# A change to a kernel

A Trainium2 kernel in Tile. Each change is traced through the code before it is run; then its result is given, and at the end why.

## The inputs

From the reference program:

~~~python
D_MODEL = 1024
BATCH = 1
SEQ = 512
DEPTH = 2
N_MIXERS = 2
RMS_EPS = 1e-6
GM_CHUNK = 128
GM_WIDTH = 2 * D_MODEL
GM_GROUPS = 8
GM_GROUP_DIM = GM_WIDTH // GM_GROUPS
RET_QK_DIM = 256
RET_HEADS = D_MODEL // RET_QK_DIM
RET_V_DIM = 2 * D_MODEL // RET_HEADS
RET_CHUNK = 128
ROPE_BASE = 10000.0
D_FF = 4 * D_MODEL
N_A = (DEPTH + 1) // 2
N_B = DEPTH // 2
kernel_name = "hybrid_gmlp_retention_trunk"
_drawn_inputs = setup_inputs
def setup_inputs(seed: int = 0) -> dict:
    key = jax.random.key(seed)
    ks = jax.random.split(key, 16)
    f32 = jnp.float32
    nrm = lambda k, shape, scale: jax.random.normal(k, shape, f32) * scale
    return {
        "x": nrm(ks[0], (BATCH, SEQ, D_MODEL), 1.0),
        "norm_mix_g": 1.0 + nrm(ks[1], (DEPTH, D_MODEL), 0.02),
        "norm_ffn_g": 1.0 + nrm(ks[2], (DEPTH, D_MODEL), 0.02),
        "a_w_in": nrm(ks[3], (N_A, D_MODEL, 2 * GM_WIDTH), D_MODEL ** -0.5),
        "a_b_in": nrm(ks[4], (N_A, 2 * GM_WIDTH), 0.02),
        "a_v_norm_g": 1.0 + nrm(ks[5], (N_A, GM_WIDTH), 0.02),
        "a_w_s": nrm(ks[6], (N_A, GM_GROUPS, GM_CHUNK, GM_CHUNK), GM_CHUNK ** -0.5),
        "a_b_s": 1.0 + nrm(ks[7], (N_A, GM_GROUPS, GM_CHUNK), 0.02),
        "a_w_out": nrm(ks[8], (N_A, GM_WIDTH, D_MODEL), GM_WIDTH ** -0.5),
        "b_w_in": nrm(ks[9], (N_B, D_MODEL, 2 * RET_HEADS * (RET_QK_DIM + RET_V_DIM)), D_MODEL ** -0.5),
        "b_head_norm_g": 1.0 + nrm(ks[10], (N_B, RET_HEADS * RET_V_DIM), 0.02),
        "b_w_out": nrm(ks[11], (N_B, RET_HEADS * RET_V_DIM, D_MODEL), (RET_HEADS * RET_V_DIM) ** -0.5),
        "mlp_w1": nrm(ks[12], (DEPTH, D_MODEL, D_FF), D_MODEL ** -0.5),
        "mlp_w2": nrm(ks[13], (DEPTH, D_FF, D_MODEL), D_FF ** -0.5),
        "final_norm_g": 1.0 + nrm(ks[14], (D_MODEL,), 0.02),
    }
def setup_inputs(seed=0):
    import zlib
    import numpy as np
    out = dict(_drawn_inputs(seed))
    spreads = {}
    factors = {'a_b_in': 2.947,
     'a_v_norm_g': 16.573,
     'a_b_s': 18.127,
     'b_head_norm_g': 147.601,
     'final_norm_g': 23.462,
     'norm_ffn_g': 4.578}
    for name, (base, spread) in spreads.items():
        noise = np.random.default_rng([zlib.crc32(name.encode()), seed]).standard_normal(out[name].shape)
        drawn = base * np.exp(spread * noise) if base else spread * noise
        out[name] = __import__('jax').numpy.asarray(drawn.astype(out[name].dtype))
    for name, factor in factors.items():
        out[name] = (out[name] * factor).astype(out[name].dtype)
    return out
~~~

## The kernel

This version passes the check below. Parts that the changes do not touch are left out, as marked.

~~~python
from contextlib import ExitStack
import numpy as np
import concourse.bass as bass
import concourse.tile as tile
from concourse import mybir
from concourse.masks import make_identity
from concourse._compat import with_exitstack
F32 = mybir.dt.float32
F32R = mybir.dt.float32r
I32 = mybir.dt.int32
AF = mybir.ActivationFunctionType
ALU = mybir.AluOpType
PSUM = bass.MemoryType.PSUM
P = 128
T = 512
D = 1024
KD = D // P
NT = T // P
FF = 4096
GW = 2048
H = 4
DK = 256
DV = 512
EPS = 1e-6
GELU_C = 0.7978845608028654
GELU_K = 0.044715
# ... lines 27 to 37 stand in the diff
        raw = Raw(w[rows[0] : rows[1], c : c + 256].rearrange("(k p) n -> p k n", p=P))
        for i in range(2):
            out.append(Piece(raw, (slice(None), slice(None), slice(i * P, (i + 1) * P)), [P, 8, P]))
    return out
def pieces_t(w, rows, cols, parts=1):
    out = []
    for r in range(rows[0], rows[1], 512):
        raw = Raw(w[r : r + 512, cols[0] : cols[1]].rearrange("(k p) n -> p k n", p=P), parts)
        for i in range(2):
            out.append(Piece(raw, (slice(None), slice(2 * i, 2 * i + 2), slice(None)), [P, 2, 512]))
    return out
def pieces_o(w, rows, cols):
    out = []
    for c in range(cols[0], cols[1], 512):
        raw = Raw(w[rows[0] : rows[1], c : c + 512].rearrange("(k p) n -> p k n", p=P))
        for i in range(2):
            out.append(Piece(raw, (slice(None), slice(None), slice(i * 256, (i + 1) * 256)), [P, 4, 256]))
    return out
@with_exitstack
def trunk(ctx, tc, x, norm_mix_g, norm_ffn_g, a_w_in, a_b_in, a_v_norm_g, a_w_s, a_b_s, a_w_out,
          b_w_in, b_head_norm_g, b_w_out, mlp_w1, mlp_w2, final_norm_g, trig, decay, out):
    nc = tc.nc
# ... lines 60 to 70 stand in the diff
        return work.tile([P, T], F32, tag=tag, name=name, bufs=bufs)
    def zt(name):
        return tmp(name, "z", 4)
    def z2t(name):
        return tmp(name, "z2", 4)
    def acc(name):
        return psum.tile([P, 512], F32, tag="acc", name=name, bufs=6)
    def mis(name):
        return psum.tile([P, 512], F32, tag="mis", name=name, bufs=2)
    def f32(ap):
        return ap.bitcast(F32)
    ident = keep.tile([P, P], F32, name="ident")
    onesr = keep.tile([P, P], F32R, name="onesr")
    rows = keep.tile([P, P], F32, name="rows")
    rows2 = keep.tile([16, P], F32, name="rows2")
    gT = keep.tile([P, 80], F32, name="gT")
    wide = keep.tile([P, D], F32, name="wide")
    rbc, r2bc = wide[:, 0:T], wide[:, T:D]
    r4 = keep.tile([P, NT], F32, name="r4")
    rh4 = keep.tile([P, NT], F32, name="rh4")
    vgh = keep.tile([P, 16], F32, name="vgh")
    ssqv = keep.tile([P, NT, 4], F32, name="ssqv")
    rs4 = keep.tile([P, NT], F32, name="rs4")
    r2 = keep.tile([P, NT], F32, name="r2")
    ssf = keep.tile([P, NT, 2], F32, name="ssf")
    ms0 = keep.tile([P, NT], F32, name="ms0")
# ... lines 97 to 104 stand in the diff
        norm_mix_g.rearrange("l (k p) -> (l k) p", p=P),
        norm_ffn_g.rearrange("l (k p) -> (l k) p", p=P),
        a_v_norm_g.rearrange("l (k p) -> (l k) p", p=P),
        b_head_norm_g.rearrange("l (k p) -> (l k) p", p=P),
        a_b_in[0:1, 0:GW].rearrange("l (k p) -> (l k) p", p=P),
    ]
    nc.scalar.dma_start(out=rows2, in_=vecs[0])
    nc.scalar.copy(out=onesr, in_=rows)
    MIX, FFN, VG, HG, BU = 0, 16, 32, 48, 64
# ... lines 114 to 132 stand in the diff
                nc.gpsimd.dma_start(out=r.tile, in_=src, accum_op=ALU.add)
            pos["raw"] += 1
    def prep_tiles(i):
        p = order[i]
        p.hi = wts.tile(p.shape, F32R, tag="wH", name=f"wH{i}", bufs=4)
        p.lo = wts.tile(p.shape, F32R, tag="wL", name=f"wL{i}", bufs=3)
    def prep(upto, low=None):
# ... lines 140 to 155 stand in the diff
    def advance():
        for g in list(pending):
            if next(g, "end") == "end":
                pending.remove(g)
    def flush():
        while pending:
            advance()
    def refill():
        n = pos["done"]
        prep(n + (LOOK if n >= 4 else 1), n + (LOOK - 1 if n >= 4 else 1))
# ... lines 166 to 173 stand in the diff
    def mm3(ps, ah, al, bh, bl, start, stop, resumed=False):
        for i, (a, b) in enumerate(((ah, bh), (ah, bl), (al, bh))):
            nc.tensor.matmul(ps, lhsT=a, rhs=b, start=start and i == 0, stop=stop and i == 2, skip_group_check=resumed)
    state = {}
# ... lines 178 to 184 stand in the diff
    def squares(k, gcol):
        if k == 0:
            state["ssq"] = tmp(f"ssq{gcol}", "ssq", 1)
            nc.scalar.activation(state["ssq"], xT[k], AF.Square)
        else:
            sq = tmp(f"sq{gcol}_{k}", "sq")
            nc.scalar.activation(sq, xT[k], AF.Square)
            nc.gpsimd.tensor_tensor(out=state["ssq"], in0=state["ssq"], in1=sq, op=ALU.add)
    def rsqrt(dst, a, n, name):
        y, t = [work.tile([P, n], F32, tag=f"rs{i}_{n}", name=f"{name}_{i}", bufs=2) for i in range(2)]
        nc.vector.tensor_scalar(out=t.bitcast(I32), in0=a.bitcast(I32), scalar1=1, scalar2=None, op0=ALU.logical_shift_right)
        nc.vector.tensor_scalar(out=y.bitcast(I32), in0=t.bitcast(I32), scalar1=-1.0, scalar2=float(0x5F3759DF - (1 << 31)), op0=ALU.mult, op1=ALU.add)
        for i in range(3):
            nc.vector.tensor_mul(t, y, y)
            nc.vector.scalar_tensor_tensor(out=t, in0=t, scalar=0.5, in1=a, op0=ALU.mult, op1=ALU.mult)
            nc.vector.scalar_tensor_tensor(out=dst if i == 2 else y, in0=t, scalar=1.5, in1=y, op0=ALU.subtract, op1=ALU.mult)
# ... lines 201 to 205 left out
    def split(src, name, low=nc.vector):
        tag = "uz" if src.shape[1] == T else "small"
        hi, lo = [work.tile(list(src.shape), F32R, tag=tag, name=f"{name}_{i}", bufs=2) for i in range(2)]
        nc.scalar.copy(out=hi, in_=src)
        low.tensor_tensor(out=lo, in0=src, in1=f32(hi), op=ALU.subtract)
        return hi, lo
    def stats(ssq, dst, scale, name):
        hi, lo = split(ssq, f"st_{name}", nc.gpsimd)
        yield
        ps = mis(f"st_{name}")
        nc.tensor.matmul(ps, lhsT=onesr, rhs=hi, start=True, stop=False)
        nc.tensor.matmul(ps, lhsT=onesr, rhs=lo, start=False, stop=True)
        own = tmp(f"own_{name}", "uz")
        a = work.tile([P, NT], F32, tag="ms", name=f"ms_{name}", bufs=2)
        nc.vector.tensor_tensor(out=by_token(own), in0=by_token(ps), in1=diag_mask, op=ALU.mult)
# ... lines 221 to 226 left out
        for part in split(src, f"sp_{name}"):
# ... lines 228 to 231 left out
        ps = mis(f"bc_{name}")
        nc.tensor.matmul(ps, lhsT=onesr, rhs=d[0], start=True, stop=False)
        nc.tensor.matmul(ps, lhsT=onesr, rhs=d[1], start=False, stop=True)
        nc.scalar.copy(out=dst, in_=ps)
# ... lines 236 to 244 left out
    def mm_o(p, t, ps, bH, bL):
        ts = slice(t * P, (t + 1) * P)
        for k in range(4):
            mm3(ps, p.hi[:, k, ts], p.lo[:, k, ts], bH[:, k, :], bL[:, k, :], k == 0, k == 3)
    def feat(p, bufs, evac, name, behind=None, bank=acc):
        def run(p):
            ps = bank(name)
            mm_f(p, ps, *bufs(), range(8), 7)
            advance()
            refill()
            if behind:
                behind()
            launch(evac(ps))
        step(run, p)
    def feat_late(p, q, evacs, name):
        def run(p, q):
            pa, pb = acc(f"{name}a"), acc(f"{name}b")
            flush()
            for r, ps in ((p, pa), (q, pb)):
                mm_f(r, ps, hH, hL, range(7), 7)
            for r, ps in ((p, pa), (q, pb)):
                mm_f(r, ps, hH, hL, [7], 7)
            advance()
            refill()
            launch(evacs[0](pa))
            launch(evacs[1](pb))
        step(run, p, q)
    def tokens(plist, bufs, evac, name, behind=None, last=None):
        accs = {}
        behind = behind or {}
        def one(i):
            def run(p):
                if i == 0:
                    for n in range(NT):
                        accs[n] = acc(f"{name}_{n}")
                aH, aL = bufs()
                for n in range(NT):
                    s = slice(n * P, (n + 1) * P)
                    for k in range(2):
                        kk = 2 * i + k
                        mm3(accs[n], aH[kk][:, s], aL[kk][:, s], p.hi[:, k, :], p.lo[:, k, :], kk == 0, kk == 7)
                advance()
                refill()
                if i in behind:
                    behind[i]()
                if i == 3:
                    for n in range(NT):
                        launch(evac(n, accs[n]))
            return run
        for i, p in enumerate(plist[:2] if last else plist):
            step(one(i), p)
        if last:
            step(lambda *ps: last(bufs, accs, evac, *ps), *plist[2:])
    def hs():
        return hH, hL
    win = a_w_in[0]
    v_raw, gu, yH, yL, bx = {}, {}, {}, {}, {}
    xr2 = [big([P, 2, NT, 256], F32, f"xr{b}") for b in range(2)]
    xb = x.rearrange("o (n p) d -> p (o n) d", p=P)
    def load_x(b, h=None):
        s = slice(0, 256) if h is None else slice(h * P, (h + 1) * P)
        nc.sync.dma_start(out=xr2[b // 2][:, b % 2, :, s], in_=xb[:, :, b * 256 + s.start : b * 256 + s.stop])
    def load_a():
        bx["v"] = big([P, GW], F32, "bvb")
        nc.sync.dma_start(out=bx["v"], in_=a_b_in[0, GW : 2 * GW].partition_broadcast(P))
        bx["ws"] = big([P, 2, 8, P], F32, "ws")
        nc.sync.dma_start(out=bx["ws"][:, 0], in_=a_w_s[0].rearrange("g t s -> t g s"))
    def columns(src, lo, hi):
        n = hi - lo
        ps = mis(f"g_t{lo}")
        nc.tensor.transpose(ps[:, 0:n], src[0:n, :], ident[0:n, 0:n])
        nc.vector.tensor_copy(gT[:, lo:hi], ps[:, 0:n])
    def x_chunk(k, first=None):
        ps = (mis, acc)[k // 2 % 2](f"xt{k}")
# ... lines 319 to 324 stand in the diff
            first[1]()
            nc.vector.scalar_tensor_tensor(out=hL[k], in0=ps, scalar=g, in1=f32(hH[k]), op0=ALU.mult, op1=ALU.subtract)
            nc.scalar.copy(out=xT[k], in_=ps)
        else:
            nc.scalar.copy(out=xT[k], in_=ps)
            norm_split(k, MIX)
    def ws_prep():
        w = bx["ws"]
        for i in range(2):
            ps = mis(f"wst{i}")
            for g in range(4):
                nc.tensor.transpose(ps[:, g * P : (g + 1) * P], w[:, 0, 4 * i + g, :], ident)
            nc.scalar.copy(out=w[:, 1, 4 * i : 4 * i + 4, :], in_=ps.rearrange("p (g t) -> p g t", t=P))
# ... lines 338 to 340 left out
        nc.gpsimd.tensor_scalar(out=bsh, in0=bsh, scalar1=0.5, scalar2=None, op0=ALU.mult)
        nc.gpsimd.tensor_scalar(out=vgh, in0=gT[:, VG : VG + 16], scalar1=0.5, scalar2=None, op0=ALU.mult)
    def gelu2(dst, z, z2):
        nc.vector.scalar_tensor_tensor(out=z2, in0=z2, scalar=1.0 / GELU_K, in1=z, op0=ALU.add, op1=ALU.mult)
        nc.scalar.activation(z2, z2, AF.Tanh, scale=GELU_C * GELU_K)
        yield
        nc.vector.scalar_tensor_tensor(out=dst, in0=z2, scalar=1.0, in1=z, op0=ALU.add, op1=ALU.mult)
    def evac_v(j):
        def ev(n, ps):
            if n == 0:
                v_raw[j] = big([P, NT, 512], F32, f"v{j}")
            z, z2 = zt(f"vz{j}_{n}"), z2t(f"vs{j}_{n}")
            nc.vector.scalar_tensor_tensor(out=z, in0=ps, scalar=r4[:, n : n + 1], in1=bx["v"][:, j * 512 : (j + 1) * 512], op0=ALU.mult, op1=ALU.add)
            nc.scalar.activation(z2, z, AF.Square)
            yield
            yield from gelu2(v_raw[j][:, n, :], z, z2)
            nc.scalar.activation(z2, v_raw[j][:, n, :], AF.Square, accum_out=ssqv[:, n, j : j + 1])
        return ev
# ... lines 359 to 370 left out
    def evac_u(f):
        def ev(ps):
            j, c = f // 4, f % 4
            if c == 0:
                gu[j] = big([P, 4, T], F32, f"gu{j}")
            z, z2 = zt(f"uz{f}"), z2t(f"us{f}")
            nc.vector.tensor_mul(z, ps, rbc)
            nc.scalar.activation(z, z, AF.Identity, bias=gT[:, BU + f : BU + f + 1])
            nc.scalar.activation(z2, z, AF.Square)
            yield
            yield from gelu2(gu[j][:, c, :], z, z2)
        return ev
    def gate(f):
        j, c, g = f // 4, f % 4, f // 2
        ps = mis(f"sg{f}")
        for n in range(NT):
            nc.tensor.matmul(ps[:, n * P : (n + 1) * P], lhsT=v_raw[j][:, n, c * P : (c + 1) * P], rhs=bx["ws"][:, 1, g, :], start=True, stop=True)
        def gen():
            if c == 0:
                yH[j] = big([P, 4, T], F32R, f"yH{j}")
                yL[j] = big([P, 4, T], F32R, f"yL{j}")
            s = zt(f"sg{f}")
            nc.vector.scalar_tensor_tensor(
# ... lines 394 to 397 left out
                op0=ALU.mult,
                op1=ALU.add,
            )
            nc.gpsimd.tensor_tensor(out=s, in0=s, in1=gu[j][:, c, :], op=ALU.mult)
            yield
            nc.scalar.copy(out=yH[j][:, c, :], in_=s)
            yield
            nc.vector.tensor_sub(out=yL[j][:, c, :], in0=s, in1=f32(yH[j][:, c, :]))
        launch(gen())
    def evac_x(gcol=None, scaled=False):
        def ev(i, ps):
            if scaled:
                t = tmp(f"xs{i}", "uz")
                nc.vector.tensor_mul(t, ps, r2bc)
                nc.vector.tensor_add(xT[i], xT[i], t)
            else:
                nc.vector.tensor_add(xT[i], xT[i], ps)
# ... lines 415 to 428 stand in the diff
                    if behind:
                        behind()
                ev(2 * i + t, ps)
        step(run, p)
    def nxt(g, times=1):
        return lambda: [next(g, None) for _ in range(times)]
    nrm = norm("mix0")
    vl = [pieces_t(win, (0, D), (GW + 512 * j, GW + 512 * (j + 1)), parts=4 if j == 0 else 1) for j in range(4)]
    accs0 = {}
    def two_chunks(i):
        prep(i + 2)
        for k in (2 * i + 2, 2 * i + 3):
            x_chunk(k)
        for k in (2 * i, 2 * i + 1):
            squares(k, MIX)
    def v0(i):
        def run(p):
            if i == 0:
                for n in range(NT):
                    accs0[n] = acc(f"v0_{n}")
            if i in (1, 2):
                two_chunks(i)
            for k in range(2):
# ... lines 452 to 454 left out
                if i == 3:
                    prep(5 + k)
                    if k == 0:
                        squares(6, MIX)
                        squares(7, MIX)
                    next(nrm)
                wh, wl = p.hi[:, k, :], p.lo[:, k, :]
                for j, (h, w) in enumerate(((hH, wh), (hH, wl), (hL, wh))):
# ... lines 463 to 494 left out
    do(lambda: v_scale(2))
# ... lines 496 to 501 left out
    do(advance)
    for i in range(4):
        O(1, i, 8 + i)
        if i == 2:
            do(lambda: v_scale(3))
# ... lines 507 to 510 left out
    do(flush)
    for i in range(4):
        O(3, i)
    aH, aL = {}, {}
    def evac_a(q, i):
        def ev(ps):
            b = 2 * q + i // 4
            if i % 4 == 0:
                aH[b] = big([P, 4, T], F32R, f"aH{q}_{i}")
                aL[b] = big([P, 4, T], F32R, f"aL{q}_{i}")
            h, l = aH[b][:, i % 4, :], aL[b][:, i % 4, :]
            r, s = zt(f"r{i}"), z2t(f"rr{i}")
            nc.scalar.activation(r, ps, AF.Relu)
            nc.scalar.activation(s, r, AF.Square)
            nc.vector.tensor_mul(h, r, r)
            yield
            nc.vector.tensor_sub(out=l, in0=s, in1=f32(h))
        return ev
    def acts(q):
# ... lines 530 to 563 stand in the diff
    tab, qk, vv, pp, oo, gt = {}, {}, {}, {}, {}, {}
    POFF = [0, 512, 896, 1152]
    def load_b():
        tab["t"] = big([P, 4, T], F32, "trg")
        nc.sync.dma_start(out=tab["t"][:, 0:2, :], in_=trig)
        tab["d"] = big([P, H, T], F32, "dec")
        nc.sync.dma_start(out=tab["d"], in_=decay)
    def trig_scaled():
        for i in range(2):
            nc.vector.tensor_mul(tab["t"][:, 2 + i, :], tab["t"][:, i, :], rbc)
    def rope(h, which, pa, pb):
        cos, sin = tab["t"][:, 2, :], tab["t"][:, 3, :]
        if which == 0:
            qk[h] = (big([P, 4, T], F32R, f"qkH{h}"), big([P, 4, T], F32R, f"qkL{h}"))
        m = [zt(f"m{h}{which}{i}") for i in range(4)]
# ... lines 579 to 582 left out
        nc.gpsimd.tensor_tensor(out=m[0], in0=m[0], in1=m[1], op=ALU.subtract)
        nc.gpsimd.tensor_tensor(out=m[2], in0=m[2], in1=m[3], op=ALU.add)
        yield
        for i, mm in ((0, m[0]), (1, m[2])):
            hi, lo = qk[h][0][:, 2 * which + i, :], qk[h][1][:, 2 * which + i, :]
            nc.scalar.copy(out=hi, in_=mm)
            nc.vector.tensor_sub(out=lo, in0=mm, in1=f32(hi))
    def qk_unit(h, behind=None):
        behind = behind or {}
        for which in range(2):
            c0 = (QW, KW)[which] + h * DK
            pl = pieces_f(bw, (0, D), (c0, c0 + DK))
            got = []
            def evac(ps, which=which, got=got):
                got.append(ps)
                return rope(h, which, *got) if len(got) == 2 else iter(())
            for i in range(2):
                feat(pl[i], hs, evac, f"qk{h}{which}{i}", behind.get(2 * which + i))
    def evac_vv(h):
        def ev(n, ps):
            if n == 0:
                vv[h] = (big([P, NT, DV], F32R, f"vvH{h}"), big([P, NT, DV], F32R, f"vvL{h}"))
            hi, lo = vv[h][0][:, n, :], vv[h][1][:, n, :]
            nc.scalar.activation(hi, ps, AF.Copy, scale=r4[:, n : n + 1])
            nc.vector.scalar_tensor_tensor(out=lo, in0=ps, scalar=r4[:, n : n + 1], in1=f32(hi), op0=ALU.mult, op1=ALU.subtract)
            return iter(())
        return ev
    def scores(h, j):
# ... lines 611 to 614 left out
        ps = mis(f"sc{h}{j}")
# ... lines 616 to 618 left out
        def gen():
            pm = tmp(f"pm{h}{j}", "sq")
            hi, lo = pp[h][0][:, POFF[j] : POFF[j] + n], pp[h][1][:, POFF[j] : POFF[j] + n]
# ... lines 622 to 626 left out
    def av(h, c):
# ... lines 628 to 630 left out
        ph, pl = pp[h]
        ps = mis(f"av{h}{c}")
# ... lines 633 to 666 left out
    def evac_g(h, c):
        def ev(ps):
            if c == 0:
                gt[h] = big([P, 4, T], F32, f"gt{h}")
            z, s = zt(f"gz{h}{c}"), z2t(f"gs{h}{c}")
            nc.vector.tensor_mul(z, ps, rbc)
            nc.scalar.activation(s, z, AF.Sigmoid)
            yield
            nc.vector.tensor_mul(gt[h][:, c, :], z, s)
        return ev
    def v_unit(h, behind=None):
        tokens(pieces_t(bw, (0, D), (VW + h * DV, VW + (h + 1) * DV)), hs, evac_vv(h), f"vv{h}", behind)
    def g_unit(h, behind):
        pl = pieces_f(bw, (0, D), (GWT + h * DV, GWT + (h + 1) * DV))
        for i in range(4):
            feat(pl[i], hs, evac_g(h, i), f"g{h}_{i}", behind.get(i))
    def o_unit(h, gcol=None, behind=None):
        behind = behind or {}
        pl = pieces_o(b_w_out[0], (h * DV, (h + 1) * DV), (0, D))
# ... lines 686 to 701 left out
    o_unit(0, behind=finish_head(1))
# ... lines 703 to 712 left out
        ps = mis(f"tt{c}{n}")
        for k in range(4):
            nc.tensor.transpose(ps[:, k * P : (k + 1) * P], xT[4 * c + k][:, n * P : (n + 1) * P], ident)
        nc.scalar.copy(out=xtok[c][:, n, :], in_=ps)
    nrm_f1 = norm("ffn1")
    def s2():
        next(nrm_f1, None)
        nc.vector.tensor_mul(r2, r4, r4)
    def evac_last(q, c):
        def ev(n, ps):
            xv = xtok[c][:, n, :]
            nc.vector.scalar_tensor_tensor(out=xv, in0=ps, scalar=r2[:, n : n + 1], in1=xv, op0=ALU.mult, op1=ALU.add)
            if q == 3:
                nc.scalar.activation(tmp(f"fsq{c}{n}", "sq"), xv, AF.Square, accum_out=ssf[:, n, c : c + 1])
                if c == 0:
                    nc.vector.tensor_scalar(out=ms0[:, n : n + 1], in0=ssf[:, n, 0:1], scalar1=1.0 / D, scalar2=EPS, op0=ALU.mult, op1=ALU.add)
                nc.gpsimd.tensor_tensor(out=xv, in0=xv, in1=wide[:, 512 * c : 512 * (c + 1)], op=ALU.mult)
            return iter(())
# ... lines 731 to 752 left out
    def ends(bufs, accs, evac, *ps):
        aH, aL = bufs()
# ... lines 755 to 777 left out
    def evac_n(q, i):
        def ev(ps):
            b = 2 * q + i // 4
            if i % 4 == 0:
                aF[b] = big([P, 4, T], F32, f"aF{q}_{i}")
            a = aF[b][:, i % 4, :]
            if "rbc" in state:
                r = zt(f"r{i}")
                nc.vector.scalar_tensor_tensor(out=r, in0=ps, scalar=0.0, in1=rbc, op0=ALU.max, op1=ALU.mult)
                nc.scalar.activation(a, r, AF.Square)
                return
            nc.scalar.activation(a, ps, AF.Relu)
            while "rbc" not in state:
                yield
            nc.vector.tensor_mul(a, a, rbc)
            nc.scalar.activation(a, a, AF.Square)
            yield
        return ev
    def seven(q):
        w = mlp_w2[1]
        def part(i, j):
            r, c = 1024 * q + 512 * i, 512 * j
            return w[r : r + 512, c : c + 512].rearrange("(k p) n -> p k n", p=P)
        t1 = Raw(part(0, 0), adds=[part(0, 1)])
        t2 = Raw(part(1, 1), adds=[part(1, 1)], over=t1)
        t4 = Raw(part(1, 0), adds=[part(1, 0)], over=t2)
        wraws = [Raw(part(0, 0)), t1, Raw(part(1, 0)), t2, Raw(part(1, 1)), Raw(part(0, 1), adds=[part(1, 1)]), t4]
        pl = [[Piece(r, (slice(None), slice(2 * i, 2 * i + 2), slice(None)), [P, 2, 512]) for i in range(2)] for r in wraws]
        lo_t, hi_t = slice(0, T // 2), slice(T // 2, T)
        sums, parts, banks = {}, {}, {}
        def block(h, ts, c):
            return aF[2 * q + h][:, 2 * c : 2 * c + 2, ts]
        def half(v):
            return v.rearrange("p (k t) -> p k t", t=T // 2)
        def make(s):
            def src(c):
# ... lines 814 to 828 left out
            for c in range(2):
                v = src(c)
                hi, lo = sp[:, 0, 2 * c : 2 * c + 2, :], sp[:, 1, 2 * c : 2 * c + 2, :]
# ... lines 832 to 835 left out
        OUT = [((0, 0), ALU.add), ((1, 1), ALU.add), ((0, 0), ALU.add), ((0, 1), ALU.subtract), ((0, 1), ALU.add), ((1, 1), ALU.subtract), ((1, 0), ALU.add)]
        def one(s, i):
            def run(p):
                bk = BANK[s]
                if i == 0 and s in FIRST:
                    banks[bk] = [acc(f"sm{q}{bk}{t}") for t in range(2)]
                sp = parts[s]
                for t in range(2):
                    ts = slice(t * P, (t + 1) * P)
                    for k in range(2):
                        kk = 2 * i + k
                        mm3(banks[bk][t], sp[:, 0, kk, ts], sp[:, 1, kk, ts], p.hi[:, k, :], p.lo[:, k, :], s in FIRST and kk == 0, kk == 3, True)
                advance()
                refill()
                if i == 0 and s < 6:
                    make(s + 1)
                if i == 1:
                    (m, n), op = OUT[s]
                    for t in range(2):
                        xv = xtok[n][:, 2 * m + t, :]
                        nc.vector.tensor_tensor(out=xv, in0=xv, in1=banks[bk][t], op=op)
            return run
        return (lambda: make(0)), [lambda s=s: [step(one(s, i), pl[s][i]) for i in range(2)] for s in range(7)]
    def got_rbc():
        next(nrm_f1, None)
        state["rbc"] = True
    tt = {2: [(0, 0), (0, 1)], 3: [(0, 2)], 4: [(0, 3)], 5: [(1, 0)], 6: [(1, 1)], 7: [(1, 2), (1, 3)]}
    norms = {2: nxt(nrm_f1), 3: s2, 4: nxt(nrm_f1), 5: got_rbc}
    def behind_up0(i):
        for a in tt.get(i, []):
            to_tokens(*a)
        if i in norms:
            norms[i]()
    def load_gain():
# ... lines 870 to 876 stand in the diff
    for q in range(3):
        pl = pieces_f(mlp_w1[1], (0, D), (1024 * (q + 1), 1024 * (q + 2)))
        first, products = seven(q)
        do(first)
        for i in range(8):
            feat(pl[i], hs, evac_n(q + 1, i) if q < 2 else evac_a(3, i), f"up1{q + 1}_{i}", bank=mis)
            if i < 7:
                products[i]()
    do(load_gain)
# ... lines 886 to 897 stand in the diff
    load_a()
    warm = mis("warm")
    for _ in range(5):
        nc.tensor.matmul(warm[:, 0:P], lhsT=ident, rhs=ident, start=True, stop=True)
    columns(rows2, 0, 16)
# ... lines 903 to 911 stand in the diff
        fn(*ps)
        refill()
        if pos["done"] >= 100 and not loaded_b:
            load_b()
            loaded_b = True
    flush()
_INS = ["x", "norm_mix_g", "norm_ffn_g", "a_w_in", "a_b_in", "a_v_norm_g", "a_w_s", "a_b_s", "a_w_out",
        "b_w_in", "b_head_norm_g", "b_w_out", "mlp_w1", "mlp_w2", "final_norm_g"]
_OUTS = [((1, T, D), "float32")]
def _tables():
    f = np.float32
    lin = np.arange(DK // 2, dtype=f) * f(1.0 / (DK // 2 - 1))
    lin[-1] = 1.0
    inv = f(1.0) / np.power(10000.0, lin.astype(np.float64)).astype(f)
    ang = (np.arange(T, dtype=f)[:, None] * inv[None, :]).astype(np.float64)
    trig = np.stack([np.cos(ang).T, np.sin(ang).T], axis=1).astype(f)
    lg = np.log((f(1.0) - f(2.0) ** (f(-5.0) - np.arange(H, dtype=f))).astype(f)).astype(np.float64)
    diff = np.arange(T)[None, :] - np.arange(P)[:, None]
# ... lines 930 to 932 left out
def kernel(**inputs):
# ... lines 934 to 940 left out
    for name, a in given:
        a = np.ascontiguousarray(a)
        arrays[f"in_{name}_dram"] = a
        args.append(nc.dram_tensor(f"in_{name}_dram", a.shape, mybir.dt.from_np(a.dtype), kind="ExternalInput").ap())
    for i, (shape, dtype) in enumerate(_OUTS):
        dt = mybir.dt.from_np(np.dtype(dtype))
        args.append(nc.dram_tensor(f"out_{i}_dram", shape, dt, kind="ExternalOutput").ap())
# ... lines 948 to 952 left out
~~~

## The check

Each version is built for the chip and then run in the instruction-level simulator with its race detector on. The run must end, and the outputs must be finite and agree with the reference within bounds. A version can fail by a data race, a semaphore race, a deadlock, NaN or inf, wrong values, a read of memory that it has not written, or a refusal by the build. The simulator fills memory that was never written with NaN and refuses most reads of bytes that still belong to an earlier tile. Tile gives a tile its slot at its first write; tiles of one tag take their slots in the order in which the code first writes them, while other ready work may be reordered; a deadlock over slots is found when the kernel is built.

## Change 1, to the kernel above

~~~diff
--- before.py
+++ after.py
@@ -27,11 +27,16 @@
 class Raw:
     def __init__(self, src, parts=1, adds=(), over=None):
         self.src, self.parts, self.tile, self.done = src, parts, None, 0
-        self.adds, self.over, self.split = adds, over, 0
+        self.adds, self.over, self.next, self.slot, self.split, self.uses = adds, over, None, None, 0, 0
+        if over is not None:
+            over.next = self
+    def free(self):
+        return self.split >= self.uses and (self.next is None or self.next.free())
 class Piece:
-    def __init__(self, raw, view, shape):
-        self.raw, self.view, self.shape = raw, view, shape
-        self.hi = self.lo = None
+    def __init__(self, raw, view, shape, raws=(), make=None, over=None):
+        self.raws, self.view, self.shape = [raw, *raws], view, shape
+        self.make, self.over = make, over
+        self.src = self.hi = self.lo = None
 def pieces_f(w, rows, cols):
     out = []
     for c in range(cols[0], cols[1], 256):
@@ -60,11 +65,11 @@
     ctx.enter_context(tc.manual_schedule())
     keep = ctx.enter_context(tc.tile_pool(name="keep", bufs=1))
     wts = ctx.enter_context(tc.tile_pool(name="wts", bufs=3))
-    bigp = ctx.enter_context(tc.tile_pool(name="bigp", bufs=14))
+    bigp = ctx.enter_context(tc.tile_pool(name="bigp", bufs=16))
     work = ctx.enter_context(tc.tile_pool(name="work", bufs=2))
     psum = ctx.enter_context(tc.tile_pool(name="psum", bufs=6, space=PSUM))
     LOOK = 3
-    ahead = {"raws": 2}
+    extra = []
     def big(shape, dt, name):
         return bigp.tile(shape, dt, tag="big", name=name)
     def tmp(name, tag, bufs=2):
@@ -97,8 +102,7 @@
     keep.tile([P, 320], F32, name="fill")
     xT2 = [big([P, 4, T], F32, f"xT{b}") for b in range(2)]
     xT = [xT2[k // 4][:, k % 4, :] for k in range(KD)]
-    hH = [keep.tile([P, T], F32R, name=f"hH{k}") for k in range(KD)]
-    hL = [keep.tile([P, T], F32R, name=f"hL{k}") for k in range(KD)]
+    hH, hL = [None] * KD, [None] * KD
     make_identity(nc, ident)
     nc.gpsimd.memset(rows, 1.0)
     vecs = [
@@ -114,19 +118,35 @@
     order, steps, raws, pending = [], [], [], []
     pos = {"raw": 0, "piece": 0, "low": 0, "done": 0}
     def load_part(r):
-        if r.tile is None:
-            r.tile = big([P] + list(r.src.shape[1:]), F32, f"raw{raws.index(r)}")
         s = r.src.shape[1] // r.parts
         i = r.done
         nc.sync.dma_start(out=r.tile[:, i * s : (i + 1) * s, :], in_=r.src[:, i * s : (i + 1) * s, :])
         r.done += 1
-    def load_raws(upto):
-        while pos["raw"] < min(upto, len(raws)):
+    def place(r):
+        a, shape, name = raws.index(r), [P] + list(r.src.shape[1:]), f"raw{raws.index(r)}"
+        if r.next is not None:
+            return big(shape, F32, name)
+        used = [x.slot for x in raws[:a] if x.slot is not None and not x.free()]
+        if used.count("own") < 2:
+            r.slot = "own"
+            return wts.tile(shape, F32, tag="raw", name=name, bufs=2)
+        for i, t in enumerate(extra):
+            if i not in used:
+                r.slot = i
+                return t.rearrange("p (a b) -> p a b", a=shape[1])
+        return None
+    def load_raws():
+        while pos["raw"] < len(raws):
             r = raws[pos["raw"]]
             if r.over is not None:
-                if r.over.split < 2:
+                if r.over.split < r.over.uses:
                     return
                 r.tile, r.done = r.over.tile, r.parts
+            elif r.tile is None:
+                t = place(r)
+                if t is None:
+                    return
+                r.tile = t
             while r.done < r.parts:
                 load_part(r)
             for src in r.adds:
@@ -140,16 +160,25 @@
         low = upto if low is None else low
         while pos["piece"] < min(upto, len(order)):
             p = order[pos["piece"]]
-            load_raws(raws.index(p.raw) + ahead["raws"])
+            if p.over is not None:
+                lower(order.index(p.over) + 1)
+            while any(raws.index(r) >= pos["raw"] for r in p.raws):
+                load_raws()
+                if any(raws.index(r) >= pos["raw"] for r in p.raws):
+                    lower(pos["low"] + 1)
             prep_tiles(pos["piece"])
-            nc.scalar.copy(out=p.hi, in_=p.raw.tile[p.view])
+            p.src = p.make() if p.make else p.raws[0].tile[p.view]
+            nc.scalar.copy(out=p.hi, in_=p.src)
             pos["piece"] += 1
+        lower(low)
+    def lower(low):
         while pos["low"] < min(low, len(order)):
             p = order[pos["low"]]
-            nc.vector.tensor_sub(out=p.lo, in0=p.raw.tile[p.view], in1=f32(p.hi))
-            p.raw.split += 1
+            nc.vector.tensor_sub(out=p.lo, in0=p.src, in1=f32(p.hi))
+            for r in p.raws:
+                r.split += 1
             pos["low"] += 1
-            load_raws(raws.index(p.raw) + ahead["raws"])
+            load_raws()
     def launch(g):
         if next(g, "end") != "end":
             pending.append(g)
@@ -166,8 +195,9 @@
     def step(fn, *ps):
         for p in ps:
             order.append(p)
-            if p.raw not in raws:
-                raws.append(p.raw)
+            raws.extend(r for r in p.raws if r not in raws)
+            for r in p.raws:
+                r.uses += 1
         steps.append((fn, ps))
     def do(fn):
         step(lambda: fn())
@@ -178,7 +208,13 @@
     def norm_chunk(k, gcol):
         norm_split(k, gcol)
         squares(k, gcol)
+    def fresh_h(k):
+        if k % 4 == 0:
+            for h, n in ((hH, "hH"), (hL, "hL")):
+                t = big([P, 4, T], F32R, f"{n}{k}")
+                h[k : k + 4] = [t[:, i, :] for i in range(4)]
     def norm_split(k, gcol):
+        fresh_h(k)
         g = gT[:, gcol + k : gcol + k + 1]
         nc.vector.tensor_scalar_mul(hH[k], xT[k], g)
         nc.vector.scalar_tensor_tensor(out=hL[k], in0=xT[k], scalar=g, in1=f32(hH[k]), op0=ALU.mult, op1=ALU.subtract)
@@ -319,6 +355,7 @@
         for n in range(NT):
             nc.tensor.transpose(ps[:, n * P : (n + 1) * P], xr2[k // 4][:, k // 2 % 2, n, (k % 2) * P : (k % 2 + 1) * P], ident)
         if first:
+            fresh_h(k)
             g = gT[:, MIX + k : MIX + k + 1]
             first[0]()
             nc.vector.tensor_scalar_mul(hH[k], ps, g)
@@ -415,14 +452,15 @@
             if gcol is not None:
                 norm_chunk(i, gcol)
         return ev
-    def out_piece(p, i, h, name, gcol=None, before=None, behind=None):
-        ev = evac_x(gcol)
+    def out_piece(p, i, h, name, gcol=None, before=None, behind=None, act=None, bank=acc, scaled=False):
+        ev = evac_x(gcol, scaled)
+        hi, lo = act or (yH, yL)
         def run(p):
             if before:
                 before()
             for t in range(2):
-                ps = acc(f"{name}{h}_{i}{t}")
-                mm_o(p, t, ps, yH[h], yL[h])
+                ps = bank(f"{name}{h}_{i}{t}")
+                mm_o(p, t, ps, hi[h], lo[h])
                 if t == 1:
                     advance()
                     refill()
@@ -530,34 +568,151 @@
         def get():
             return tuple([d[j][:, c, :] for j in (2 * q, 2 * q + 1) for c in range(4)] for d in (aH, aL))
         return get
-    def up(l, q, behind=None, late=False):
-        pl = pieces_f(mlp_w1[l], (0, D), (1024 * q, 1024 * (q + 1)))
+    HT = T // 2
+    hb, sums = {}, {}
+    def half(v):
+        return v.rearrange("p (k t) -> p k t", t=HT)
+    def halves(gcol):
+        hn = [big([P, 4, T], F32, f"hn{gcol}_{c}") for c in range(2)]
+        def part(c, j, l):
+            return hn[c][:, 2 * j : 2 * j + 2, l * HT : (l + 1) * HT]
+        for c in range(2):
+            for j in range(2):
+                for u in range(2):
+                    k = 4 * j + 2 * c + u
+                    nc.vector.scalar_tensor_tensor(out=hn[c][:, 2 * j + u, :], in0=xT[k], scalar=gT[:, gcol + k : gcol + k + 1], in1=rbc, op0=ALU.mult, op1=ALU.mult)
+                yield
+        def block(name, c, v, sign=1.0):
+            if c == 0:
+                hb[name] = big([P, 2, 4, HT], F32R, f"hb{gcol}_{name}")
+            hi, lo = [hb[name][:, i, 2 * c : 2 * c + 2, :] for i in range(2)]
+            if sign == 1.0:
+                nc.scalar.copy(out=hi, in_=v)
+                nc.vector.tensor_sub(out=lo, in0=v, in1=f32(hi))
+            else:
+                nc.scalar.activation(hi, v, AF.Copy, scale=sign)
+                nc.vector.scalar_tensor_tensor(out=lo, in0=v, scalar=sign, in1=f32(hi), op0=ALU.mult, op1=ALU.subtract)
+        for c in range(2):
+            block("n11", c, part(c, 0, 0), -1.0)
+            yield
+        for c in range(2):
+            nc.vector.tensor_sub(out=part(c, 0, 0), in0=part(c, 0, 0), in1=part(c, 0, 1))
+            block("t1", c, part(c, 0, 0))
+            yield
+        for c in range(2):
+            nc.vector.tensor_add(out=part(c, 0, 0), in0=part(c, 0, 0), in1=part(c, 1, 1))
+            block("t2", c, part(c, 0, 0))
+            yield
+        for c in range(2):
+            block("21", c, part(c, 1, 0))
+            yield
+        for c in range(2):
+            nc.vector.tensor_sub(out=part(c, 0, 1), in0=part(c, 0, 1), in1=part(c, 1, 1))
+            block("t3", c, part(c, 0, 1))
+            yield
+        for c in range(2):
+            block("22", c, part(c, 1, 1))
+            yield
+        for c in range(2):
+            nc.vector.tensor_sub(out=part(c, 1, 0), in0=part(c, 1, 0), in1=part(c, 0, 0))
+            block("t4", c, part(c, 1, 0))
+            yield
+    def seven_f(w, c0, evac, name):
+        f = [Raw(w[:, c0 + 256 * i : c0 + 256 * (i + 1)].rearrange("(k p) n -> p k n", p=P)) for i in range(2)]
+        def part(i, j):
+            return f[i].tile[:, 4 * j : 4 * j + 4, :]
+        def add(slot, a, b):
+            def make():
+                if "t" not in sums:
+                    sums["t"] = big([P, 2, 4, HT], F32, "sums")
+                t = sums["t"][:, slot]
+                nc.vector.tensor_add(out=t, in0=part(*a), in1=t if b is None else part(*b))
+                return t
+            return make
+        def piece(i, j):
+            return Piece(f[i], (slice(None), slice(4 * j, 4 * j + 4), slice(None)), [P, 4, HT])
+        def total(a, b, slot=0, over=None):
+            return Piece(f[0], None, [P, 4, HT], raws=[f[1]], make=add(slot, a, b), over=over)
+        s1 = total((1, 0), (1, 1))
+        s2 = total((0, 0), None, over=s1)
+        s4 = total((0, 1), None, over=s2)
+        plan = [("a", piece(0, 0), "n11"), ("c", s1, "t1"), ("a", s2, "t2"), ("b", piece(0, 1), "21"),
+                ("a", total((0, 0), (1, 0), 1), "t3"), ("c", s4, "22"), ("a", piece(1, 1), "t4")]
+        banks, kept = {}, {}
+        def snap(key, bank, scale=1.0):
+            kept[key] = z2t(f"{name}{key}")
+            nc.scalar.activation(kept[key], banks[bank], AF.Copy, scale=scale)
+        def quarter(i, l, bank, key, op):
+            z = zt(f"{name}z{i}{l}")
+            nc.vector.tensor_tensor(out=z, in0=banks[bank], in1=kept[key], op=op)
+            launch(evac(i, l, z, False))
+        then = [lambda: snap("s", "a", -1.0), lambda: snap("e", "c"), lambda: snap("v", "a"),
+                lambda: quarter(0, 0, "b", "s", ALU.add), lambda: quarter(1, 1, "a", "e", ALU.subtract),
+                lambda: quarter(0, 1, "c", "v", ALU.subtract), lambda: launch(evac(1, 0, banks["a"], True))]
+        def one(n):
+            bank, _, hname = plan[n]
+            def run(p):
+                first = bank not in banks
+                if first:
+                    banks[bank] = acc(f"{name}{bank}")
+                h = hb[hname]
+                for u in range(2):
+                    us = slice(u * P, (u + 1) * P)
+                    for k in range(4):
+                        mm3(banks[bank][:, u * HT : (u + 1) * HT], p.hi[:, k, us], p.lo[:, k, us], h[:, 0, k, :], h[:, 1, k, :],
+                            first and u == 0 and k == 0, k == 3, True)
+                advance()
+                refill()
+                then[n]()
+            return run
+        return [lambda n=n: step(one(n), plan[n][1]) for n in range(7)]
+    def evac_a7(b):
+        def ev(i, l, v, in_psum):
+            if b not in aH:
+                aH[b] = big([P, 4, T], F32R, f"aH{b}")
+                aL[b] = big([P, 4, T], F32R, f"aL{b}")
+            h, lo = [d[b][:, 2 * i : 2 * i + 2, l * HT : (l + 1) * HT] for d in (aH, aL)]
+            r, s = zt(f"ar{b}{i}{l}") if in_psum else v, z2t(f"as{b}{i}{l}")
+            nc.scalar.activation(r, v, AF.Relu)
+            nc.scalar.activation(s, r, AF.Square)
+            nc.vector.tensor_mul(h, half(r), half(r))
+            yield
+            nc.vector.tensor_sub(out=lo, in0=half(s), in1=f32(h))
+        return ev
+    def down_b(b, gcol=None, scaled=False, behind=None):
+        pl = pieces_o(mlp_w2[0], (512 * b, 512 * (b + 1)), (0, D))
         behind = behind or {}
-        i = 0
-        if late:
-            feat_late(pl[0], pl[1], (evac_a(q, 0), evac_a(q, 1)), f"up{l}{q}")
-            i = 2
-        while i < 8:
-            feat(pl[i], hs, evac_a(q, i), f"up{l}{q}_{i}", behind.get(i))
-            i += 1
-    def down(l, q, gcol=None):
-        pl = pieces_f(mlp_w2[l], (1024 * q, 1024 * (q + 1)), (0, D))
-        ev = evac_x(gcol, True)
-        do(flush)
-        for i in range(8):
-            def evac(ps, i=i):
-                ev(i, ps)
-                return iter(())
-            feat(pl[i], acts(q), evac, f"dn{l}{q}_{i}")
+        return [lambda i=i: out_piece(pl[i], i, b, "dn", gcol, act=(aH, aL), bank=mis, scaled=scaled, behind=behind.get(i)) for i in range(4)]
     nrm_f0 = norm("ffn0", square=True)
-    up(0, 0, {2: nxt(nrm_f0), 3: nxt(nrm_f0, 2), 5: nxt(nrm_f0)}, late=True)
-    up(0, 1)
-    down(0, 0)
-    up(0, 2)
-    down(0, 1)
-    up(0, 3)
-    down(0, 2)
-    down(0, 3, gcol=MIX + 8)
+    h7 = halves(FFN)
+    build = nxt(h7)
+    pl = pieces_f(mlp_w1[0], (0, D), (0, 1024))
+    feat_late(pl[0], pl[1], (evac_a(0, 0), evac_a(0, 1)), "up00")
+    do(nxt(nrm_f0))
+    for i in (2, 3):
+        feat(pl[i], hs, evac_a(0, i), f"up00_{i}", nxt(nrm_f0))
+    do(flush)
+    do(lambda: extra.append(big([P, 2048], F32, "more0")))
+    dn = down_b(0, scaled=True, behind={0: nxt(h7, 2), 1: nxt(h7), 2: nxt(h7)})
+    for i in range(4):
+        feat(pl[4 + i], hs, evac_a(0, 4 + i), f"up00_{4 + i}", nxt(nrm_f0) if i == 0 else nxt(h7, 2 if i == 1 else 1))
+        dn[i]()
+    do(flush)
+    do(lambda: extra.append(big([P, 2048], F32, "more1")))
+    dn = down_b(1, scaled=True, behind={0: nxt(h7, 3), 1: nxt(h7, 3), 2: nxt(h7, 2)})
+    for b in range(2, 8):
+        x7 = seven_f(mlp_w1[0], 512 * b, evac_a7(b), f"up0{b}")
+        for m in "d0d1xxd2xxd3xxx" if b == 2 else "xxd0xxd1xxd2xd3":
+            if m == "x":
+                x7.pop(0)()
+                if b == 2 and len(x7) > 4:
+                    do(build)
+            elif m != "d":
+                dn[int(m)]()
+        dn = down_b(b, gcol=MIX + 8 if b == 7 else None)
+    do(lambda: (flush(), sums.clear(), hb.clear(), extra.clear()))
+    for d in dn:
+        d()
     bw = b_w_in[0]
     QW, KW, VW, GWT = 0, H * DK, 2 * H * DK, 2 * H * DK + H * DV
     nrm1 = norm("mix1")
@@ -870,7 +1025,7 @@
         nc.sync.dma_start(out=wide, in_=final_norm_g.partition_broadcast(P))
         nc.vector.tensor_scalar_mul(wide, wide, 0.125)
     pl = pieces_f(mlp_w1[1], (0, D), (0, 1024))
-    do(lambda: ahead.update(raws=4))
+    do(lambda: extra.append(big([P, 2048], F32, "more2")))
     feat_late(pl[0], pl[1], (evac_n(0, 0), evac_n(0, 1)), "up10")
     for i in range(2, 8):
         feat(pl[i], hs, evac_n(0, i), f"up10_{i}", lambda i=i: behind_up0(i))
@@ -886,12 +1041,13 @@
     down_t(3)
     for h in range(2):
         load_x(0, h)
+        raws[0].tile = raws[0].tile or place(raws[0])
         load_part(raws[0])
     load_x(1)
     load_part(raws[0])
     load_part(raws[0])
     load_x(2)
-    load_raws(2)
+    load_raws()
     load_x(3)
     for i in range(1, 5):
         nc.sync.dma_start(out=rows[(i - 1) * 16 : i * 16, :], in_=vecs[i])
@@ -903,9 +1059,9 @@
     prep_tiles(0)
     for k in range(2):
         p = order[0]
-        x_chunk(k, [lambda: nc.scalar.copy(out=p.hi[:, k, :], in_=p.raw.tile[:, k, :]),
-                    lambda: nc.vector.tensor_sub(out=p.lo[:, k, :], in0=p.raw.tile[:, k, :], in1=f32(p.hi[:, k, :]))])
-    pos["piece"] = pos["low"] = 1
+        x_chunk(k, [lambda: nc.scalar.copy(out=p.hi[:, k, :], in_=p.raws[0].tile[:, k, :]),
+                    lambda: nc.vector.tensor_sub(out=p.lo[:, k, :], in0=p.raws[0].tile[:, k, :], in1=f32(p.hi[:, k, :]))])
+    pos["piece"] = pos["low"] = raws[0].split = 1
     loaded_b = False
     for fn, ps in steps:
         pos["done"] += len(ps)
~~~

### Trace

1. Hunks in order.
- Raw/Piece: `uses`, `next`, `slot` and `free()`; a piece may read several raws and may have a `make`.
- Pools: `bigp` goes from 14 to 16 slots; the `extra` list is new.
- `hH`/`hL` leave `keep` and become `big` tiles.
- `place`, `load_raws`, `lower`: raws go to `wts` tag "raw" (2 bufs) or to an `extra` tile.
- `fresh_h`; `x_chunk` calls it.
- `out_piece`: new `act`, `bank`, `scaled`.
- FFN 0: `halves`, `seven_f`, `evac_a7`, `down_b` replace `up`/`down`.
- Layer 1 gets "more2"; the start-up raw code is adapted.
- `load_b` and its trigger `pos["done"] >= 100` are untouched.

2. Space. A raw, a `big` tile and an `extra` tile are each 2048 fp32, or 8 KiB per partition. `hH`/`hL` gave up 16 × 2 KiB = 32 KiB of `keep`. Two more `big` slots take 16 KiB and two raw slots take 16 KiB. The change is zero, so there is no SBUF growth.

3. Start-up raws. `place(raws[0])` finds `used` empty and takes "own". Four `load_part` calls set `done` to 4. `load_raws()` then places raw 1 as "own"; raw 2 finds two "own" and no extra, so it returns. `raws[0].split = 1` covers the piece split by hand, and piece 1's `lower` brings it to `uses` = 2. Consistent.

4. Is the seven-product algebra right? Bank a starts as −A00·B00; c as (A10+A11)(B00−B01). After `t2`, a adds (A00+A10+A11)(B00−B01+B11). b + s = A01B10 + A00B00 = C00. After `t3`, a − e = A10B01 + A11B11 = C11. c with s4·B11, less v, = A00B01 + A01B11 = C01. The last a = A10B00 + A11B10 = C10. All four match.

5. PSUM flags. `start` is true only for `first and u == 0 and k == 0`. The Trainium skill's PSUM page states that the first matmul's flag clears the written bits of the whole bank on the quadrants written, and that a later matmul without it overwrites where the bit is clear. So the u = 1 columns begin by overwriting, then accumulate. Three acc banks of six and two mis banks are used. Closed.

6. z2 slots (4). s, e, v take three and as00 the fourth. By as11, `quarter(0, 0, "b", "s", ...)` has already read s; by as01, quarter(1,1) has read e too. No cycle here.

7. Does `halves` read `xT` before the residual changes it? In `dn[0]`, t = 0 runs `ev(2 * i + t, ps)`, which does `nc.vector.tensor_add(xT[i], xT[i], t)` on xT[0]. Only at t = 1 does `behind()` run `nxt(h7, 2)`, whose first trip reads `in0=xT[k]` for k = 0, 1. Thus xT[0] already contains hidden block 0's contribution, while xT[1] does not. Products for b = 2..7 would use a wrong chunk 0 of the normalised input. Chunks 4, 5 are read there too, and 2, 3, 6, 7 in up00_5, all before their updates. This is a value fault in one of eight chunks, too large to hide in rounding.

8. `big` slots in FFN 0, early trips. Around up00_7: xT2 2, hH/hL 4, a-pair 0, a-pair 1 (4 in all), more0, hn 2, n11, t1 = 15. Fits. After up00 and block 0's `down`: xT2 2, a-pair 1 2, more0/more1 2, hn 2, n11, t1, t2, 21, t3, 22 (6) = 14. `sums` makes 15 and t4 16. hn then dies after t4's last block, and aH2/aL2 take its slots: 2 + 2 + 7 + 1 + 4 = 16. That is full, with nothing spare.

9. Steady trips b = 3..7. Fixed up to trip b = 7: xT2 2, extras 2, `hb` 7, `sums` 1 = 12. All are used again through b = 7: every `plan` entry reads `hb`, `make` rewrites `sums["t"]`, and raws return to the extras. The order is "xxd0xxd1xxd2xd3". `then[3]` launches the first quarter, which writes `aH[b]`, at the fourth x; d1..d3 of block b−1 come later. So two pairs overlap: 12 + 4 = 16. The exact fit holds if nothing else asks for a `big` slot.

10. Does anything else ask? `load_b` makes "trg" and "dec", both tag "big", and writes them by DMA at once. The count: layer 0's mixer has v 4 × 4 = 16, u 2048/128 = 16, out 4 × 4 = 16, giving 48 (some of those calls are left out; the shapes and printed calls give the figure). up00 adds 8 → 56, block 0's down 4 → 60. Each loop trip adds 7 + 4 = 11: b = 2 → 71, b = 3 → 82, b = 4 → 93, b = 5 → 104. The threshold 100 is crossed after b = 5's seventh step, x4. Formerly FFN 0 had 64 pieces, so the trigger fell near its end at 112; now it ends at 130. A miscount of a few pieces still leaves the trigger inside the loop.

11. Following it. At that point live: 12 fixed, pair 4, pair 5 = 16. trg and dec wait for pair 4, released after d3 of trip b = 5; they take both slots. They live into layer 1, where `rope` reads `tab["t"]` and the scores use the decay. Now 14 + pair 5 = 16.

At b = 6, x3 launches `quarter(0, 0, ...)`; `nc.vector.tensor_mul(h, half(r), half(r))` is aH6's first write and needs a slot. The only ones to come free earliest are pair 5's, after d1, d2 and d3 of trip b = 6. Those matmuls need `p.lo`, written by VectorE's `lower` with lookahead 2, so d3's lo is emitted after the stuck multiply. The kernel is traced under `tc.manual_schedule()`, so VectorE issues its instructions in the written order. So the multiply waits for d3 and d3 waits for the multiply.

12. Could order rescue it? Tiles of one tag are first written in code order, so trg and dec precede aH6. Under `tc.manual_schedule()` other ready work cannot move ahead on its engine, and d3 still sits before any freeing of the fixed 12: hb, sums and extras are needed in b = 7. With 14 held, two pairs cannot coexist, while the code's order requires them to.

13. Remaining places. At the end, `fresh_h` runs after `hb.clear()`, when hb, sums and extras have had their last use. "more2" is an unwritten tile until a raw uses it.

14. Weighing. Two faults: the slot cycle of steps 10–11, found when the kernel is built, and the contaminated xT[0] of step 7, which would show only in the output. The build comes first, so the forecast is a deadlock over the `big` slots, caused by `load_b` firing mid-loop; wrong values would follow if the slots somehow fitted.

Verdict before the run: it deadlocks (chance of passing: 4 in 100).

### Result

The version deadlocked.

~~~text
DeadlockException: Deadlock detected!
Tile aH6_4492 (needed by I-4497, InstTensorTensor from kernel.py::678) is waiting for a slot of tag 'big' of pool 'bigp' (bufs=16); all of that tag's slots are held by aH5_4115, aL5_4116, dec_4192, hb16_21_2834, hb16_22_2917, hb16_n11_2628, hb16_t1_2708, hb16_t2_2828, hb16_t3_2876, hb16_t4_2987, more0_2466, more1_2790, sums_2822, trg_4190, xT0_87, xT1_88.
Tile raw52_4595 (needed by I-4596, InstDMACopy from kernel.py::123) is waiting for a slot of tag 'raw' of pool 'wts' (bufs=2); all of that tag's slots are held by raw47_4153, raw50_4456.
If the tiles on a line above must be live at the same time, raise bufs= for their tag or give some of them another tag.
  line 1104, in kernel: with _tile.TileContext(nc) as tc:
~~~

## Trying a fix

Steps 10 and 11 found it: aH6 lacks a slot because trg and dec sit beside aH5, aL5, xT0, xT1, seven hb16 tiles, more0, more1 and sums, sixteen in all. The load must follow the clearing step. Step 7's early overwrite of `xT[0]` is mended too.

~~~diff
--- before.py
+++ after.py
@@ -694,7 +694,7 @@
     do(flush)
     do(lambda: extra.append(big([P, 2048], F32, "more0")))
-    dn = down_b(0, scaled=True, behind={0: nxt(h7, 2), 1: nxt(h7), 2: nxt(h7)})
+    dn = down_b(0, scaled=True, behind={0: nxt(h7), 1: nxt(h7), 2: nxt(h7)})
     for i in range(4):
-        feat(pl[4 + i], hs, evac_a(0, 4 + i), f"up00_{4 + i}", nxt(nrm_f0) if i == 0 else nxt(h7, 2 if i == 1 else 1))
+        feat(pl[4 + i], hs, evac_a(0, 4 + i), f"up00_{4 + i}", (lambda: (next(nrm_f0, None), next(h7, None))) if i == 0 else nxt(h7, 2 if i == 1 else 1))
         dn[i]()
     do(flush)
@@ -711,5 +711,5 @@
                 dn[int(m)]()
         dn = down_b(b, gcol=MIX + 8 if b == 7 else None)
-    do(lambda: (flush(), sums.clear(), hb.clear(), extra.clear()))
+    do(lambda: (flush(), sums.clear(), hb.clear(), extra.clear(), load_b()))
     for d in dn:
         d()
@@ -1063,12 +1063,8 @@
                     lambda: nc.vector.tensor_sub(out=p.lo[:, k, :], in0=p.raws[0].tile[:, k, :], in1=f32(p.hi[:, k, :]))])
     pos["piece"] = pos["low"] = raws[0].split = 1
-    loaded_b = False
     for fn, ps in steps:
         pos["done"] += len(ps)
         fn(*ps)
         refill()
-        if pos["done"] >= 100 and not loaded_b:
-            load_b()
-            loaded_b = True
     flush()
 _INS = ["x", "norm_mix_g", "norm_ffn_g", "a_w_in", "a_b_in", "a_v_norm_g", "a_w_s", "a_b_s", "a_w_out",
~~~

Without trg and dec the loop peaks at sixteen slots. The tables are now first written after the last seven-product step, when the hb tiles and sums have had their last use, and still before layer 1. The first `halves` trip now precedes the first write of `xT[0]`; the trip total is unchanged. Layer 1 keeps eight slots beside xT, tables, hH and hL, likely as before. Left-out lines of `norm` and of layer 1 are the main risk. Chance of passing: 73 in 100.

The patched version passed the check.

The pass confirms that no slot cycle remains and that the outputs agree. It was not run on a chip. The patch cures the fault. "The load must follow the clearing step" is stricter than the rule: by the slot count, a load placed after the first writes of `aH7` and `aL7` could wait for pair 6's slots; that was not run. The `xT[0]` edit was never run alone, so no run shows whether the check needs it. "the first write of `xT[0]`" is false: start-up writes it; the trip precedes FFN 0's first addition. Layer 1's "likely as before" rested on left-out lines.

## Why change 1 failed

The rule follows from the check's text: a tile takes its slot at its first write, in code order. A full tag alone is only a wait; it is a deadlock when no slot of the tag can come free until the waiting write has run. So a long-lived tile must not take a slot that the loop's next first write needs. Before the change hb, sums and the extras did not exist, and piece 100 fell in `down(0, 2)`, after the last activation tiles of FFN 0 had been written.

On a chip. The build stops while the instructions are being ordered, so no program exists and nothing reaches a chip.

The trace in hindsight. Steps 9 to 11 decided it: the fixed slots, the crossing of 100 in trip b = 5, and the multiply waiting on pair 5. Their slot counts and their cycle are sound. Step 13 is false on the extras: `load_raws` refills free slots after each split, so at the clearing step the extras hold raws that are still to be split. The verdict does not rest on it. Step 1 leaves out that `place` gives a raw with a `next` a `big` slot, which matters in layer 1 only. Step 10's 48 partly rested on left-out lines; the result agrees with it. Step 7's second fault stands in the printed order: `dn[0]` adds into xT[0] before `behind()` reads it. Its effect was not run, so "too large to hide in rounding" is a guess. The patched version lacks it, since the first `halves` trip runs behind up00_4. The trace did not foresee the `raw52` wait.

To carry over. When a change lengthens a phase or adds long-lived tiles to a shared tag, recount where a trigger on a progress counter such as `pos["done"] >= 100` now falls, and total the live tiles of that tag at that point and at the next first write.
